# Splitting the last gathered v-row additions between VectorE and TensorE, and moving the dense tiles' output norm earlier

A Trainium2 kernel in raw Bass, reviewed for correctness before it was run.

## The reference

~~~python
import math
import jax, jax.numpy as jnp
from jax import lax
import numpy as np
D_MODEL = 1024
BATCH = 1
SEQ = 512
DEPTH = 1
MIX_WIDTH = D_MODEL
SGU_WIDTH = MIX_WIDTH // 2
SGU_HEADS = 4
SGU_HEAD_DIM = SGU_WIDTH // SGU_HEADS
SGU_CHUNK = 128
RET_WIDTH = MIX_WIDTH - SGU_WIDTH
RET_HEADS = 4
RET_HEAD_DIM = RET_WIDTH // RET_HEADS
RET_CHUNK = 128
ROPE_BASE = 10000.0
IN_WIDTH = 2 * SGU_WIDTH + 4 * RET_WIDTH
IN_SPLITS = (SGU_WIDTH, 2 * SGU_WIDTH, 2 * SGU_WIDTH + RET_WIDTH,
             2 * SGU_WIDTH + 2 * RET_WIDTH, 2 * SGU_WIDTH + 3 * RET_WIDTH)
PEER_HEADS = 8
PEER_N_KEYS = 128
PEER_N_EXPERTS = PEER_N_KEYS * PEER_N_KEYS
PEER_TOPK = 16
PEER_QUERY_DIM = 256
PEER_KEY_DIM = PEER_QUERY_DIM // 2
PEER_TOKEN_BLOCK = 128
LN_EPS = 1e-5
GN_EPS = 1e-5
DEEPNORM_ALPHA = (2.0 * DEPTH) ** 0.25
DEEPNORM_BETA = (8.0 * DEPTH) ** -0.25
kernel_name = "hybrid_sgu_retention_peer_deepnorm"
def _layer_norm(x, w, b):
    xf = x.astype(jnp.float32)
    mu = xf.mean(-1, keepdims=True)
    var = jnp.square(xf - mu).mean(-1, keepdims=True)
    return ((xf - mu) * lax.rsqrt(var + LN_EPS) * w + b).astype(x.dtype)
def _rotary(x):
    s, dh = x.shape[1], x.shape[-1]
    half = dh // 2
    inv = ROPE_BASE ** (-jnp.arange(half, dtype=jnp.float32) / half)
    ang = jnp.arange(s, dtype=jnp.float32)[:, None] * inv[None, :]
    cos = jnp.cos(ang)[:, None, :]
    sin = jnp.sin(ang)[:, None, :]
    x1, x2 = x[..., :half], x[..., half:]
    return jnp.concatenate([x1 * cos - x2 * sin, x1 * sin + x2 * cos], -1).astype(x.dtype)
def _spatial_gating_group(u, v, ln_w, ln_b, w_s, b_s):
    u = jax.nn.gelu(u, approximate=False)
    v = _layer_norm(jax.nn.gelu(v, approximate=False), ln_w, ln_b)
    b, s, w = v.shape
    c = s // SGU_CHUNK
    vr = v.reshape(b, c, SGU_CHUNK, SGU_HEADS, SGU_HEAD_DIM)
    mixed = jnp.einsum('hlm,bcmhd->bclhd', w_s, vr) + b_s.T[None, None, :, :, None]
    return u * mixed.reshape(b, s, w).astype(u.dtype)
def _retention_one_direction(q, k, v, log_g, include_diag):
    b, h, s, dk = q.shape
    dv = v.shape[-1]
    L = RET_CHUNK
    c = s // L
    q = q.reshape(b, h, c, L, dk)
    k = k.reshape(b, h, c, L, dk)
    v = v.reshape(b, h, c, L, dv)
    pos = jnp.arange(L, dtype=jnp.float32)
    diff = pos[:, None] - pos[None, :]
    mask = (diff >= 0) if include_diag else (diff > 0)
    decay = jnp.where(mask[None], jnp.exp(jnp.maximum(diff, 0.0)[None] * log_g[:, None, None]), 0.0)
    scores = jnp.einsum('bhcld,bhcmd->bhclm', q, k) * decay[None, :, None]
    o_inner = jnp.einsum('bhclm,bhcmv->bhclv', scores, v)
    k_w = jnp.exp((L - 1 - pos)[None, :] * log_g[:, None])
    chunk_state = jnp.einsum('bhcld,bhclv->bhcdv', k * k_w[None, :, None, :, None], v)
    g_chunk = jnp.exp(L * log_g)[:, None, None]
    def step(state, s_c):
        return g_chunk * state + s_c, state
    _, prev = lax.scan(step, jnp.zeros_like(chunk_state[:, :, 0]), jnp.moveaxis(chunk_state, 2, 0))
    prev = jnp.moveaxis(prev, 0, 2)
    q_w = jnp.exp((pos + 1.0)[None, :] * log_g[:, None])
    o_cross = jnp.einsum('bhcld,bhcdv->bhclv', q * q_w[None, :, None, :, None], prev)
    return (o_inner + o_cross).reshape(b, h, s, dv)
def _retention_group(q, k, v, g, decay_fwd, decay_bwd, gn_w):
    b, s, _ = q.shape
    out_dtype = q.dtype
    q = _rotary(q.reshape(b, s, RET_HEADS, RET_HEAD_DIM))
    k = _rotary(k.reshape(b, s, RET_HEADS, RET_HEAD_DIM)) * (RET_HEAD_DIM ** -0.5)
    v = v.reshape(b, s, RET_HEADS, RET_HEAD_DIM)
    q, k, v = (t.transpose(0, 2, 1, 3) for t in (q, k, v))
    lg_f = jax.nn.log_sigmoid(decay_fwd.astype(jnp.float32))
    lg_b = jax.nn.log_sigmoid(decay_bwd.astype(jnp.float32))
    o_f = _retention_one_direction(q, k, v, lg_f, True)
    flip = lambda t: jnp.flip(t, axis=2)
    o_b = flip(_retention_one_direction(flip(q), flip(k), flip(v), lg_b, False))
    o = (o_f + o_b).transpose(0, 2, 1, 3).astype(jnp.float32)
    mu = o.mean(-1, keepdims=True)
    var = jnp.square(o - mu).mean(-1, keepdims=True)
    on = ((o - mu) * lax.rsqrt(var + GN_EPS)).reshape(b, s, RET_WIDTH) * gn_w
    return (jax.nn.silu(g.astype(jnp.float32)) * on).astype(out_dtype)
def _peer(h, w_q, sub_keys, u_tab, v_tab):
    b, s, d = h.shape
    q = (h @ w_q).reshape(b, s, PEER_HEADS, 2, PEER_KEY_DIM)
    scores = jnp.einsum('bshpd,hpnd->bshpn', q, sub_keys)
    top_s, top_i = lax.top_k(scores, PEER_TOPK)
    cand_s = top_s[..., 0, :, None] + top_s[..., 1, None, :]
    cand_i = top_i[..., 0, :, None] * PEER_N_KEYS + top_i[..., 1, None, :]
    cand_s = cand_s.reshape(b, s, PEER_HEADS, PEER_TOPK * PEER_TOPK)
    cand_i = cand_i.reshape(b, s, PEER_HEADS, PEER_TOPK * PEER_TOPK)
    best_s, best_pos = lax.top_k(cand_s, PEER_TOPK)
    expert_idx = jnp.take_along_axis(cand_i, best_pos, axis=-1)
    gates = jax.nn.softmax(best_s.astype(jnp.float32), axis=-1)
    n_blocks = (b * s) // PEER_TOKEN_BLOCK
    n_sel = PEER_HEADS * PEER_TOPK
    xb = h.reshape(n_blocks, PEER_TOKEN_BLOCK, d)
    ib = expert_idx.reshape(n_blocks, PEER_TOKEN_BLOCK, n_sel)
    gb = gates.reshape(n_blocks, PEER_TOKEN_BLOCK, n_sel).astype(h.dtype)
    def block(args):
        xt, it, gt = args
        act = jax.nn.gelu(jnp.einsum('td,ted->te', xt, u_tab[it]), approximate=False)
        return jnp.einsum('te,ted->td', gt * act, v_tab[it])
    out = lax.map(block, (xb, ib, gb))
    return out.reshape(b, s, d)
def setup_inputs(seed: int = 0) -> dict:
    key = jax.random.key(seed)
    ks = jax.random.split(key, 20)
    f32 = jnp.float32
    nrm = lambda k, shape, scale: jax.random.normal(k, shape, f32) * scale
    base_decay = jnp.asarray(np.log(2.0 ** (5.0 + np.arange(RET_HEADS)) - 1.0), f32)
    return {
        "x": jax.random.normal(ks[0], (BATCH, SEQ, D_MODEL), f32),
        "w_in": nrm(ks[1], (DEPTH, D_MODEL, IN_WIDTH), D_MODEL ** -0.5),
        "sgu_ln_w": 1.0 + nrm(ks[2], (DEPTH, SGU_WIDTH), 0.02),
        "sgu_ln_b": nrm(ks[3], (DEPTH, SGU_WIDTH), 0.02),
        "sgu_w_s": nrm(ks[4], (DEPTH, SGU_HEADS, SGU_CHUNK, SGU_CHUNK), SGU_CHUNK ** -0.5),
        "sgu_b": 1.0 + nrm(ks[5], (DEPTH, SGU_HEADS, SGU_CHUNK), 0.02),
        "ret_decay_fwd": base_decay[None] + nrm(ks[6], (DEPTH, RET_HEADS), 0.05),
        "ret_decay_bwd": base_decay[None] + nrm(ks[7], (DEPTH, RET_HEADS), 0.05),
        "ret_gn_w": 1.0 + nrm(ks[8], (DEPTH, RET_WIDTH), 0.02),
        "w_out": nrm(ks[9], (DEPTH, MIX_WIDTH, D_MODEL), DEEPNORM_BETA * MIX_WIDTH ** -0.5),
        "ln1_w": 1.0 + nrm(ks[10], (DEPTH, D_MODEL), 0.02),
        "ln1_b": nrm(ks[11], (DEPTH, D_MODEL), 0.02),
        "peer_w_q": nrm(ks[12], (DEPTH, D_MODEL, PEER_HEADS * PEER_QUERY_DIM), D_MODEL ** -0.5),
        "peer_sub_keys": nrm(ks[13], (DEPTH, PEER_HEADS, 2, PEER_N_KEYS, PEER_KEY_DIM), PEER_KEY_DIM ** -0.5),
        "peer_u": nrm(ks[14], (DEPTH, PEER_N_EXPERTS, D_MODEL), D_MODEL ** -0.5),
        "peer_v": nrm(ks[15], (DEPTH, PEER_N_EXPERTS, D_MODEL), DEEPNORM_BETA),
        "ln2_w": 1.0 + nrm(ks[16], (DEPTH, D_MODEL), 0.02),
        "ln2_b": nrm(ks[17], (DEPTH, D_MODEL), 0.02),
    }
def reference(x, w_in, sgu_ln_w, sgu_ln_b, sgu_w_s, sgu_b, ret_decay_fwd, ret_decay_bwd, ret_gn_w,
              w_out, ln1_w, ln1_b, peer_w_q, peer_sub_keys, peer_u, peer_v, ln2_w, ln2_b):
    for l in range(DEPTH):
        proj = x @ w_in[l]
        a_u, a_v, r_q, r_k, r_v, r_g = jnp.split(proj, IN_SPLITS, axis=-1)
        a_out = _spatial_gating_group(a_u, a_v, sgu_ln_w[l], sgu_ln_b[l], sgu_w_s[l], sgu_b[l])
        r_out = _retention_group(r_q, r_k, r_v, r_g, ret_decay_fwd[l], ret_decay_bwd[l], ret_gn_w[l])
        mixed = jnp.concatenate([a_out, r_out], axis=-1) @ w_out[l]
        h = _layer_norm(DEEPNORM_ALPHA * x + mixed, ln1_w[l], ln1_b[l])
        ffn = _peer(h, peer_w_q[l], peer_sub_keys[l], peer_u[l], peer_v[l])
        x = _layer_norm(DEEPNORM_ALPHA * h + ffn, ln2_w[l], ln2_b[l])
    return x
_drawn_inputs = setup_inputs
def setup_inputs(seed=0):
    import zlib
    import numpy as np
    out = dict(_drawn_inputs(seed))
    spreads = {}
    factors = {'sgu_ln_w': 3.209,
     'sgu_ln_b': 3.275,
     'sgu_b': 3.139,
     'ret_gn_w': 3.358,
     'ln2_w': 2.855,
     'ln2_b': 2.874}
    for name, (base, spread) in spreads.items():
        noise = np.random.default_rng([zlib.crc32(name.encode()), seed]).standard_normal(out[name].shape)
        drawn = base * np.exp(spread * noise) if base else spread * noise
        out[name] = __import__('jax').numpy.asarray(drawn.astype(out[name].dtype))
    for name, factor in factors.items():
        out[name] = (out[name] * factor).astype(out[name].dtype)
    return out
~~~

## The kernel before

This version passed the check below.

Parts that the change does not touch are left out, as marked.

~~~python
import numpy as np
import concourse.bass as bass
from concourse import mybir
from contextlib import ExitStack
P = 128
SEQ, D = 512, 1024
NT = SEQ // P
KC = D // P
GW = 512
HEADS = 4
PH, TOPK, NK = 8, 16, 128
RING = 6
TILE0 = 4
GATHERED = 2
GUNITS = GATHERED * PH
DENSE = (NT - GATHERED) * P
HALF = NK // 2
DRING = 8
FILL = list(range(16, HALF)) + list(range(16))
ROWS = GUNITS * TOPK
GROUPS = DENSE // 8
LAG = 2 * TOPK
ROUND_ROW = (80, 140)
def products_after(n):
    return [k for k in range(HALF // 2) if n == ROUND_ROW[1] + 1 + k * 15 // 8]
def chosen_before(n):
    units = []
    if n == 0:
        units.append(1)
    if n % TOPK == 2 and n // TOPK + 2 < GUNITS:
        units.append(n // TOPK + 2)
    if n >= 8 and (n - 8) % 3 == 0 and (n - 8) // 3 < DENSE // P * PH:
        units.append(GUNITS + (n - 8) // 3)
    return units
BATCH = 4
WIDE = 4
PAIRS = WIDE * TOPK + (TOPK - WIDE) * WIDE
HEAD_ORDER = list(range(TILE0, PH)) + list(range(TILE0))
ALPHA = 2.0 ** 0.25
EPS = 1e-5
SCALE = float(P) ** -0.5
STRIP = 2 * SEQ - P
NEG = -3.0e38
PIECES = 2
GATE_SCALE = 2.0 ** 14
GV, GU, GQ, GK, GRV, GG = range(6)
GROUP_COL = {GV: 512, GU: 0, GQ: 1024, GK: 1536, GRV: 2048, GG: 2560}
WRING = 4
WPART = 4
# ... lines 50 to 182 left out
def layer(nc, x, w_in, sgu_ln_w, sgu_ln_b, sgu_w_s, sgu_b, decay_fwd, decay_bwd, gn_w, w_out, ln1_w, ln1_b,
# ... lines 184 to 189 left out
    ALU, ACT = mybir.AluOpType, mybir.ActivationFunctionType
    AX = mybir.AxisListType
    JOBS, USED, FRONT = static_jobs()
    BANK = {(kind,) + arg: (b, n) for kind, arg, _, b, n in JOBS}
    ctx = ExitStack()
    with ctx:
        def sb(name, shape, dt=f32):
            return ctx.enter_context(nc.sbuf_tensor(name, shape, dt))
        def sem(name):
            return ctx.enter_context(nc.semaphore(name))
        def parts(name, shape):
            with nc.sbuf_tensor(name, shape, f32r) as view:
# ... lines 202 to 223 left out
        S = pool_mem[:, 0:8192]
# ... lines 225 to 228 left out
        X = pool_mem[:, 4096:20480].rearrange("p (i n) -> p i n", i=HALF)
# ... lines 230 to 241 left out
        ahead, behind = (mix1[:, 2048 + 1024 * i:2048 + 1024 * i + STRIP] for i in range(2))
        acc_rows = [y[:, t * D:(t + 1) * D] for t in range(GATHERED)]
        qh0 = y[:, 2 * D:2 * D + 512].rearrange("p (s q n) -> p s q n", s=2, q=2)
        qh = mix1[:, D:3 * D].rearrange("p (s q n) -> p s q n", s=2, q=2)
# ... lines 246 to 248 left out
        wsT = wr[:, 0:512].rearrange("p (h n) -> p h n", h=HEADS)
        ropet = wr[:, 512:1024].rearrange("p (t a n) -> p t a n", t=NT, a=2)
        xT1 = xT[:, :, :].rearrange("p k n -> p (k n)")
        hT = xT1.rearrange("p (a k n) -> p a k n", a=2, k=KC)
        dring = [wr[:, :], y[:, 2048:3072], xT1[:, 0:1024], xT1[:, 1024:2048]] + [rows[:, s, :] for s in (6, 7, 14, 15)]
        ohj = y[:, 3072:4096].bitcast(f16).rearrange("p (b q n t) -> p b q n t", b=2, q=2, t=4)
        lookd = y[:, 3072:4096].bitcast(bf16)
        ohi = sb("ohi", [P, 2, 2, PIECES, HALF, 4], f16)
        grid = sb("grid", [P, NK, 4], f16)
        table = sb("table", [P, TOPK, TOPK], bf16)
        work = sb("work", [P, 512])
        lookg = work[:, 0:256].bitcast(bf16)
        eqi = [work[:, 256 * k:256 * k + 256].bitcast(f16).rearrange("p (q n t) -> p q n t", q=2, t=4)
               for k in range(2)]
        ident = sb("ident", [P, P])
        iota = sb("iota", [P, NK])
        dec = sb("dec", [P, 10, 2 * HEADS])
        st = sb("st", [P, 8, 6])
        mv = sb("mv", [P, 8, 2])
        nw = sb("nw", [P, 4, 8])
        top = sb("top", [P, 2, TOPK])
        topi = sb("topi", [P, BATCH + 1, 2, TOPK], u32)
        pos = sb("pos", [P, BATCH + 1, TOPK], u32)
        posab = sb("posab", [P, BATCH, 2, TOPK], u32)
        topb = sb("topb", [P, BATCH, 2, TOPK, 4], bf16)
        posb = sb("posb", [P, BATCH, 2, TOPK], bf16)
        pick = sb("pick", [P, 2, TOPK])
        best = sb("best", [P, GUNITS, TOPK])
        idx = sb("idx", [P, GUNITS, TOPK], i32)
        negmax = sb("negmax", [P, GUNITS])
        esum = sb("esum", [P, GUNITS])
        rsum = sb("rsum", [P, GUNITS])
        dots = sb("dots", [P, 4, TOPK])
        wgt = sb("wgt", [P, 2, TOPK])
        sel = sb("sel", [P, 2, 2, PH, TOPK])
        gated = sb("gated", [P, 2 * PH, TOPK])
# ... lines 285 to 288 left out
        ps = ctx.enter_context(nc.psum_tensor("ps", [P, 8, 512], f32))
# ... lines 290 to 314 left out
        s_wqd = sem("wq_used")
        s_qh, s_sc = sem("query_ready"), sem("key_scores_ready")
        s_qh0, s_sc0 = sem("query0_ready"), sem("key_scores0_ready")
        s_best, s_exp = sem("best_ready"), sem("exp_ready")
        s_idx = sem("indices_ready")
        s_u = [sem(f"urow_gathered{s}") for s in range(RING)]
        s_v = [sem(f"vrow_gathered{s}") for s in range(RING)]
        s_dot, s_gel, s_vadd = sem("dots_done"), sem("gelu_ready"), sem("vrows_added")
        s_blk = [sem(f"block_loaded{s}") for s in range(DRING)]
        s_even, s_vblkd = sem("even_block_used"), sem("v_block_used")
        s_chosen, s_off, s_dexp = sem("dense_chosen"), sem("offsets_ready"), sem("dense_exp_ready")
        s_gates, s_selT = sem("gates_ready"), sem("selT_ready")
        s_oh = sem("onehots_ready")
        s_act, s_wgtd = sem("dense_gelu_ready"), sem("dense_weights_ready")
        s_gx, s_gl = sem("gate_matrix_ready"), sem("dense_gelu_in_psum")
        s_vdone = sem("experts_added")
        s_ln2, s_out = sem("output_ready"), sem("output_stored")
        peer_u2, peer_v2 = peer_u[0], peer_v[0]
        w_in3 = w_in[0].rearrange("(k p) n -> p k n", p=P)
        w_out3 = w_out[0].rearrange("(k p) n -> p k n", p=P)
        w_q3 = w_q[0].rearrange("(k p) n -> p k n", p=P)
        out3 = out[0].rearrange("(t p) n -> p t n", p=P)
        def w_low(engine, g, c):
            ks = slice(c * KC // WPART, (c + 1) * KC // WPART)
            return engine.tensor_tensor(w_lo(g)[:, ks, :], w_full(g)[:, ks, :], w_hi(g)[:, ks, :].bitcast(f32),
                                        ALU.subtract)
        block = ctx.enter_context(nc.Block())
        @block.sync
        def _(sp):
            def load_group(g, parts=range(WPART)):
                if g >= 2:
                    sp.wait_ge(s_wdone, g - 1)
                c0, n = GROUP_COL[g], KC // WPART
                for c in parts:
                    sp.dma_start(w_full(g)[:, c * n:(c + 1) * n, :], w_in3[:, c * n:(c + 1) * n, c0:c0 + GW]
                                 ).then_inc(s_w[g % 2][c], 16)
            def load_x(t):
                sp.dma_start(xh[:, t * D:(t + 1) * D], x[0, t * P:(t + 1) * P, :]).then_inc(s_x[t], 16)
            load_x(0)
            load_group(GV, (0,))
            load_x(1)
            load_group(GV, (1, 2, 3))
            sp.dma_start(dec[:, 0, 0:HEADS], decay_fwd[0].partition_broadcast(P)).then_inc(s_dec, 16)
            sp.dma_start(dec[:, 0, HEADS:], decay_bwd[0].partition_broadcast(P)).then_inc(s_dec, 16)
            for t in range(2, NT):
                load_x(t)
            for i, row in enumerate((sgu_ln_w[0], sgu_ln_b[0], gn_w[0], sgu_b[0].rearrange("h l -> (h l)"))):
                sp.dma_start(gains[:, i, :], row.partition_broadcast(P)).then_inc(s_gain, 16)
            load_group(GU)
            sp.dma_start(ws_raw, sgu_w_s[0].rearrange("h l m -> l h m")).then_inc(s_ws, 16)
            sp.dma_start(keys_raw, sub_keys[0].rearrange("h q n d -> n (h q) d")).then_inc(s_keys, 16)
            load_group(GQ)
            sp.dma_start(ropet[:], rope).then_inc(s_rope, 16)
            load_group(GK)
            sp.dma_start(lnp[:, 0, :], ln1_w[0].partition_broadcast(P)).then_inc(s_ln, 16)
            sp.dma_start(lnp[:, 1, :], ln1_b[0].partition_broadcast(P)).then_inc(s_ln, 16)
            load_group(GRV)
            load_group(GG)
            sp.wait_ge(s_wdone, 6)
            for half in range(2):
                sp.dma_start(wring[:, 2 + half, :, :], w_out3[:, :, half * GW:(half + 1) * GW]
                             ).then_inc(s_wo[half], 16)
            for t in range(NT):
                load_x(t)
            sp.wait_ge(s_scored, 1)
            for n, h in enumerate(list(range(TILE0)) + HEAD_ORDER):
                if n >= 2:
                    sp.wait_ge(s_wqd, n - 1)
                sp.dma_start(wq[:, n % 2, :, :], w_q3[:, :, h * 256:(h + 1) * 256]).then_inc(s_wq[n % 2], 16)
            def load_block(b):
                r, n = divmod(b, 2 * HALF)
                if b == 1:
                    sp.wait_ge(s_sc0, TILE0)
                elif b == 2:
                    sp.wait_ge(s_wqd, TILE0 + PH)
                elif b >= DRING:
                    r0, n0 = divmod(b - DRING, 2 * HALF)
                    if n0 >= HALF:
                        sp.wait_ge(s_vblkd, r0 * HALF + n0 - HALF + 1)
                    elif n0 % 2 == 0:
                        sp.wait_ge(s_even, (r0 * HALF + n0) // 2 + 1)
                    else:
                        bank, used_ = BANK["act", r0, n0 // 2]
                        sp.wait_ge(full[bank], used_ + 1)
                if n < HALF:
                    src = u_blocks[r * HALF + (FILL[n] if r == 0 else n)]
                else:
                    e0 = (r * HALF + n - HALF) * NK
                    src = peer_v2[e0:e0 + NK, :]
                sp.dma_start(dring[b % DRING], src).then_inc(s_blk[b % DRING], 16)
            for b in range(2 * HALF):
                load_block(b)
            sp.wait_ge(s_best, PH)
            sp.dma_start(lnp2[:, 0, :], ln2_w[0].partition_broadcast(P)).then_inc(s_ln, 16)
            sp.dma_start(lnp2[:, 1, :], ln2_b[0].partition_broadcast(P)).then_inc(s_ln, 16)
            for b in range(2 * HALF, 4 * HALF):
                load_block(b)
            for t in range(GATHERED, NT):
                for half in range(2):
                    sp.wait_ge(s_ln2, 2 * t + half + 1)
                    c = half * 512
                    sp.dma_start(out3[:, t, c:c + 512], xh[:, t * D + c:t * D + c + 512]).then_inc(s_out, 16)
            sp.wait_ge(s_out, 32 * NT)
        @block.gpsimd
        def _(pool):
            nc.gpsimd.memset(ident[:], 0.0).then_inc(s_const, 1)
            nc.gpsimd.iota(iota[:], pattern=[[1, NK]], base=0, channel_multiplier=0,
                           allow_small_or_imprecise_dtypes=True).then_inc(s_const, 1)
            pool.wait_ge(s_const, 2)
            nc.gpsimd.affine_select(out=ident[:], in_=ident[:], compare_op=ALU.not_equal, fill=1.0, base=0,
                                    pattern=[[-1, P]], channel_multiplier=1).then_inc(s_const, 1)
            for g in range(GU, GG + 1):
                for c in range(WPART):
                    pool.wait_ge(s_whi, WPART * g + c + 1)
                    w_low(nc.gpsimd, g, c).then_inc(s_wlo, 1)
                if g == GK:
                    pool.wait_ge(s_mix, HEADS)
                    nc.gpsimd.iota(ahead, pattern=[[1, STRIP]], base=-(SEQ - P), channel_multiplier=-1,
                                   allow_small_or_imprecise_dtypes=True).then_inc(s_const, 1)
            pool.wait_ge(s_gain, 64)
            for t in range(NT):
                pool.wait_ge(s_gate, t + 1)
                nc.gpsimd.tensor_tensor(gate[:, t, :], gate[:, t, :], gains[:, 2, :], ALU.mult).then_inc(s_gg, 1)
            pool.wait_ge(s_gg, NT)
            for h in range(HEADS):
                pool.wait_ge(s_norm, h + 1)
                o = rnorm[:, h, :].rearrange("p (c n) -> p c n", c=NT)
                nc.gpsimd.tensor_tensor(o, o, gate[:, :, h * P:(h + 1) * P], ALU.mult).then_inc(s_rn, 1)
            pool.wait_ge(s_rT, HEADS)
            def gather_u(n):
                u, e = divmod(n, TOPK)
                if e == 0:
                    pool.wait_ge(s_idx, u + 1)
                if n >= RING:
                    pool.wait_ge(s_dot, n - RING + 1)
                nc.gpsimd.indirect_dma_start(urow[n % RING], None, peer_u2,
                                             bass.IndirectOffsetOnAxis(ap=idx[:, u, e:e + 1], axis=0)
                                             ).then_inc(s_u[n % RING], 16)
            def gather_v(n):
                u, e = divmod(n, TOPK)
                if n == 0:
                    pool.wait_ge(s_wdone, 8)
                if n >= RING:
                    pool.wait_ge(s_vadd, n - RING + 1)
                nc.gpsimd.indirect_dma_start(vrow[n % RING], None, peer_v2,
                                             bass.IndirectOffsetOnAxis(ap=idx[:, u, e:e + 1], axis=0)
                                             ).then_inc(s_v[n % RING], 16)
            for n in range(ROWS + LAG):
                if n < ROWS:
                    gather_u(n)
                if n >= LAG:
                    gather_v(n - LAG)
        @block.scalar
        def _(act):
            A = nc.scalar
            def copy(dst, src):
                return A.activation(dst, src, ACT.Copy)
            def exps(u):
                act.wait_ge(s_best, u + 1)
                A.activation(best[:, u, :], best[:, u, :], ACT.Exp, bias=negmax[:, u:u + 1],
                             accum_out=esum[:, u:u + 1]).then_inc(s_exp, 1)
            act.wait_ge(s_const, 3)
            A.activation(dots[:, 0, 0:1], ident[:, 0:1], ACT.Gelu)
            for kind, arg, by, b, n in JOBS:
                if kind == "scale":
                    t = arg[0]
                    act.wait_ge(s_h, 2 * t + 2)
                    A.activation(acc_rows[t], xh[:, t * D:(t + 1) * D], ACT.Copy, scale=ALPHA).then_inc(s_y, 1)
                    continue
                if kind == "gelu":
# ... lines 485 to 507 left out
                elif kind == "gv":
                    A.activation(vln[:, arg[0], :], bank, ACT.Gelu).then_inc(free[b], 1)
                    A.drain().then_inc(s_gv, 1)
                elif kind == "wsT":
                    copy(wsT[:], bank4).then_inc(free[b], 1)
                    A.drain().then_inc(s_wsT, 1)
                elif kind == "gu":
                    A.activation(mixT[:, arg[0], :], bank, ACT.Gelu).then_inc(free[b], 1)
                    A.drain().then_inc(s_gu, 1)
                    if arg[0] == 3:
                        act.wait_ge(s_adec, 1)
                        A.activation(dec[:, 3, :], dec[:, 2, :], ACT.Exp, scale=-1.0).then_inc(s_edec, 1)
                elif kind == "qkT":
                    w, t = arg
                    copy(qkT[:, w, :, t * P:(t + 1) * P], bank4).then_inc(free[b], 1)
                    A.drain().then_inc(s_qkT, 1)
                elif kind == "rv":
                    copy(rv[:, arg[0], :], bank).then_inc(free[b], 1)
                    A.drain().then_inc(s_rv, 1)
                    if arg[0] == 3:
                        for h in range(HEADS):
                            act.wait_ge(s_z, h + 1)
                            A.activation(strip[:, h, :], strip[:, h, :], ACT.Exp).then_inc(s_strip, 1)
                elif kind == "rg":
                    A.activation(gate[:, arg[0], :], bank, ACT.Silu).then_inc(free[b], 1)
                    A.drain().then_inc(s_gate, 1)
                elif kind == "rT":
                    copy(mixT[:, 4 + arg[0], :], bank).then_inc(free[b], 1)
                    A.drain().then_inc(s_rT, 1)
                elif kind == "hT":
                    t, half = arg
                    copy(hT[:, t // 2, 4 * half:4 * half + 4, (t % 2) * P:(t % 2 + 1) * P], bank4).then_inc(free[b], 1)
                    A.drain().then_inc(s_hT, 1)
                elif kind == "query0":
                    h = arg[0]
                    copy(qh0[:, h % 2, :, :], bank4[:, 0:2, :]).then_inc(free[b], 1)
                    A.drain().then_inc(s_qh0, 1)
                elif kind == "keys0":
                    h = arg[0]
                    copy(S4[:, 0, 2 * h:2 * h + 2, :], bank4[:, 0:2, :]).then_inc(free[b], 1)
                    A.drain().then_inc(s_sc0, 1)
                elif kind == "query":
                    n_, p = arg
                    t0 = 0 if HEAD_ORDER[n_] >= TILE0 else 1
                    copy(qh[:, n_ % 2, p, t0 * P:], bank[:, t0 * P:]).then_inc(free[b], 1)
                    A.drain().then_inc(s_qh, 1)
                elif kind == "keys":
                    n_, p = arg
                    h = HEAD_ORDER[n_]
                    t0 = 0 if h >= TILE0 else 1
                    copy(S4[:, t0:, 2 * h + p, :], bank4[:, t0:, :]).then_inc(free[b], 1)
                    A.drain().then_inc(s_sc, 1)
                elif kind == "act" and arg[0] == 0:
                    n_ = arg[1]
# ... lines 562 to 566 left out
                    A.activation(X[:, i:i + 2, :], bank.rearrange("p (i n) -> p i n", i=2), ACT.Gelu
                                 ).then_inc(free[b], 1)
                    if n_ == HALF // 2 - 1:
                        A.drain().then_inc(s_act, 1)
                elif kind == "act":
                    A.activation(bank, bank, ACT.Gelu).then_inc(s_gl, 1)
                elif kind == "gate":
                    n_ = arg[1]
                    A.activation(X[:, :, 8 * n_:8 * n_ + 8], bank.rearrange("p (t i) -> p i t", t=8), ACT.Copy,
                                 scale=1.0 / GATE_SCALE).then_inc(free[b], 1)
                    if n_ == GROUPS - 1:
                        A.drain().then_inc(s_gx, 1)
                elif kind == "selT":
                    a = arg[0]
                    copy(selT[:, 0:2, a * P:(a + 1) * P], bank4[:, 0:2, :])
                    copy(gateT[0][:, a * P:(a + 1) * P], bank4[:, 2, :]).then_inc(free[b], 1)
                    A.drain().then_inc(s_selT, 1)
            for t in range(GATHERED):
                for half in range(2):
                    act.wait_ge(s_ln2, 2 * t + half + 1)
                    c = half * 512
                    act.dma_start(out3[:, t, c:c + 512], acc_rows[t][:, c:c + 512]).then_inc(s_out, 16)
        @block.vector
        def _(dve):
            V = nc.vector
            fence = V.drain
            def rstd(var, n, post=None):
                v, r, a = nw[:, 0, 0:n], nw[:, 3, 0:n], nw[:, 1, 0:n]
                if n == 1:
                    neg_half = st[:, 7, 0:1]
                half = nw[:, 2, 0:n].bitcast(i32)
                fence()
                V.tensor_scalar(v, var, EPS, None, ALU.add)
# ... lines 600 to 616 left out
                return r
            def layer_norm(z, w, b, done=None, known=0):
                width = z.shape[-1]
                n = width // 512
# ... lines 621 to 668 left out
            for kind, arg, by, b, n in JOBS[:FRONT]:
                if kind == "wsT":
# ... lines 671 to 675 left out
                    for t in range(NT):
                        dve.wait_ge(s_gv, t + 1)
                        layer_norm(vln[:, t, :], gains[:, 0, :], gains[:, 1, :]).then_inc(s_vln, 1)
                if kind == "rv" and arg[0] == 0:
                    decay_strips()
# ... lines 681 to 683 left out
                if kind == "norm":
# ... lines 685 to 687 left out
                    for g in (h - 1, h):
                        b_ = BANK["read", g][0]
                        for c in range(NT):
                            i = NT * (g % 2) + c
                            last = V.tensor_scalar(rnorm[:, g, c * P:(c + 1) * P], ps[:, b_, c * P:(c + 1) * P],
                                                   mv[:, i, 0:1], r[:, i:i + 1], ALU.subtract, ALU.mult)
                        last.then_inc(free[b_], 1)
                        fence().then_inc(s_norm, 1)
                if by != "dve" or kind == "outA":
# ... lines 697 to 700 left out
                if kind == "xT":
# ... lines 702 to 704 left out
                    V.tensor_tensor(xlo[:, t, ks, :], bank4, xhi[:, ks, t * P:(t + 1) * P].bitcast(f32),
                                    ALU.subtract).then_inc(free[b], 1)
                    fence().then_inc(s_xT, 1)
                elif kind == "keysT":
                    q = arg[0]
                    V.tensor_copy(keysT[:, 4 * q:4 * q + 4, :], bank4).then_inc(free[b], 1)
                    fence().then_inc(s_keysT, 1)
                elif kind == "mix":
                    h = arg[0]
                    bias = gains[:, 3, h * P:(h + 1) * P].unsqueeze(1).broadcast_to([P, NT, P])
                    t4 = tmp[:, h, :].rearrange("p (c n) -> p c n", c=NT)
                    V.tensor_tensor(t4, bank4, bias, ALU.add).then_inc(free[b], 1)
                    dve.wait_ge(s_gu, h + 1)
                    fence()
                    V.tensor_tensor(mixT[:, h, :], mixT[:, h, :], tmp[:, h, :], ALU.mult).then_inc(s_mix, 1)
                elif kind == "qk":
# ... lines 721 to 733 left out
                    V.tensor_tensor(a4[:, :, 0:64], x2, sn, ALU.mult)
                    V.tensor_tensor(a4[:, :, 64:128], x1, sn, ALU.mult).then_inc(free[b], 1)
                    fence()
                    V.tensor_tensor(r4[:, :, 0:64], r4[:, :, 0:64], a4[:, :, 0:64], ALU.subtract)
                    V.tensor_tensor(r4[:, :, 64:128], r4[:, :, 64:128], a4[:, :, 64:128], ALU.add)
                    fence().then_inc(s_rot, 1)
                elif kind == "score":
# ... lines 741 to 744 left out
                    V.scalar_tensor_tensor(prob[h % 2][:, m, :], bank, SCALE, strip[:, h, c0:c0 + SEQ],
                                           ALU.mult, ALU.mult).then_inc(free[b], 1)
                    fence().then_inc(s_prob, 1)
                elif kind == "read":
# ... lines 749 to 755 left out
            def residual(t, half):
# ... lines 757 to 760 left out
                z = xh[:, t * D + half * 512:t * D + half * 512 + 512]
                V.scalar_tensor_tensor(z, z, ALPHA, ps[:, b, :], ALU.mult, ALU.add).then_inc(free[b], 1)
            def first_norm(t, known=0):
                fence()
                layer_norm(xh[:, t * D:(t + 1) * D], lnp[:, 0, :], lnp[:, 1, :], s_h, known).then_inc(s_h, 1)
            def top16(src, values, index, spare):
                V.max(values[:, 0:8], src)
                fence()
# ... lines 769 to 868 left out
            def product_row(n):
                u, e = divmod(n, TOPK)
                dve.wait_ge(s_u[n % RING], 16 * (1 + n // RING))
                V.tensor_tensor_reduce(out=urow[n % RING], in0=urow[n % RING],
                                       in1=xh[:, u // PH * D:(u // PH + 1) * D], scale=1.0, scalar=0.0,
                                       op0=ALU.mult, op1=ALU.add, accum_out=dots[:, u % 4, e:e + 1]).then_inc(s_dot, 1)
            def weights(u):
                dve.wait_ge(s_exp, u + 1)
                V.reciprocal(rsum[:, u:u + 1], esum[:, u:u + 1])
                fence()
                dve.wait_ge(s_gel, u + 1)
                V.scalar_tensor_tensor(wgt[:, u % 2, :], dots[:, u % 4, :], rsum[:, u:u + 1], best[:, u, :],
                                       ALU.mult, ALU.mult)
                fence()
            def add_row(n):
                u, e = divmod(n, TOPK)
                t = u // PH
                if n == 0:
                    dve.wait_ge(s_y, GATHERED)
                if e == 0:
                    weights(u)
                dve.wait_ge(s_v[n % RING], 16 * (1 + n // RING))
                V.scalar_tensor_tensor(acc_rows[t], vrow[n % RING], wgt[:, u % 2, e:e + 1], acc_rows[t],
                                       ALU.mult, ALU.add).then_inc(s_vadd, 1)
                fence()
            def both(part, width):
                return part.unsqueeze(1).broadcast_to([P, 2, width, 4])
            def spread(row, n, width):
                return selT[:, row, 8 * n:8 * n + 8].rearrange("p (q t) -> p q t", q=2).unsqueeze(2).broadcast_to(
                    [P, 2, width, 4])
            def first_key(r, n):
                V.tensor_tensor(eqi[n % 2], spread(0, n, HALF), both(grid[:, r * HALF:(r + 1) * HALF, :], HALF),
                                ALU.is_equal)
            def gate_rows(r, n):
                g = r * GROUPS + n
                if n + 1 < GROUPS:
                    first_key(r, n + 1)
                if r == 1 and n >= 2:
                    b, used_ = BANK["gate", r, n - 2]
                    dve.wait_ge(full[b], used_ + 1)
# ... lines 909 to 924 left out
            def dense_weights(n):
                b, used_ = BANK["gate", 0, n]
                dve.wait_ge(full[b], used_ + 1)
                if n == 0:
                    dve.wait_ge(s_act, 1)
                x3 = X[:, :, 8 * n:8 * n + 8]
                V.scalar_tensor_tensor(x3, ps[:, b, :].rearrange("p (t i) -> p i t", t=8), 1.0 / GATE_SCALE, x3,
                                       ALU.mult, ALU.mult).then_inc(free[b], 1)
            def gated_gelu(n):
                b, _ = BANK["act", 1, n]
                if n == 0:
                    dve.wait_ge(s_gx, 1)
                dve.wait_ge(s_gl, n + 1)
                x3 = X[:, 2 * n:2 * n + 2, :]
                V.tensor_tensor(x3, ps[:, b, :].rearrange("p (i n) -> p i n", i=2), x3, ALU.mult).then_inc(free[b], 1)
            def finish(z):
                return layer_norm(z, lnp2[:, 0, :], lnp2[:, 1, :], s_ln2)
            V.tensor_copy(grid[:], iota[:].unsqueeze(2).broadcast_to([P, NK, 4]))
            V.tensor_copy(table[:], iota[:, 0:TOPK].unsqueeze(2).broadcast_to([P, TOPK, TOPK]))
            dve.wait_ge(s_ln, 32)
            residual(0, 0)
            fence()
            V.bn_stats(st[:, 0, :], xh[:, 0:512])
            residual(0, 1)
            first_norm(0, known=1)
            residual(1, 0)
            residual(1, 1)
            first_norm(1)
            choose_gathered(0)
            residual(2, 0)
            residual(2, 1)
# ... lines 956 to 959 left out
            for n in range(ROWS + LAG):
# ... lines 961 to 969 left out
                for r in range(2):
                    if n == ROUND_ROW[0] and r == 0:
                        dve.wait_ge(s_selT, 2)
                        gate_pieces()
                    if n == ROUND_ROW[r]:
                        first_key(r, 0)
                        fence()
                        for g in range(GROUPS):
                            gate_rows(r, g)
                            if g and r == 0:
                                dense_weights(g - 1)
                        if r == 0:
                            dense_weights(GROUPS - 1)
                            fence().then_inc(s_wgtd, 1)
                for k in products_after(n):
                    gated_gelu(k)
                if n < ROWS:
                    product_row(n)
                if n >= LAG:
                    add_row(n - LAG)
                if n == PH * TOPK + LAG:
                    dve.wait_ge(s_ln, 64)
                    finish(acc_rows[0]).then_inc(s_ln2, 1)
                    fence()
            finish(acc_rows[1]).then_inc(s_ln2, 1)
            fence()
            dve.wait_ge(s_vdone, 1)
            for a in range(2):
                t = GATHERED + a
                z = xh[:, t * D:(t + 1) * D]
                for c in (0, 512):
                    V.scalar_tensor_tensor(z[:, c:c + 512], z[:, c:c + 512], ALPHA, acc[a][:, c:c + 512],
                                           ALU.mult, ALU.add)
                fence()
                finish(z).then_inc(s_ln2, 1)
                fence()
        @block.tensor
        def _(pe):
            T = nc.tensor
            def product(dst, lhs, rhs, n):
                for i in range(n):
                    last = T.matmul(dst, lhs(i), rhs(i), start=(i == 0), stop=(i == n - 1))
                return last
            def project(dst, g, first, x_of, w_of, x_left=True):
                xs, ws = (lambda k: x_of(xhi4, k), lambda k: x_of(xlo, k)), (w_hi(g), w_lo(g))
                for n, (xp, wp) in enumerate(((0, 0), (1, 0), (0, 1))):
                    for k in range(KC):
                        if first and k % (KC // WPART) == 0 and n != 1:
                            c = k * WPART // KC
                            if n == 0:
                                pe.wait_ge(s_whi, WPART * g + c + 1)
# ... lines 1021 to 1039 left out
            for kind, arg, by, b, n in JOBS:
                if kind in ("split", "norm", "scale", "gelu", "gates"):
                    continue
                if kind == "expert":
# ... lines 1044 to 1046 left out
                    if i % 2 == 0 and r == 1:
                        b, n = BANK["act", 1, i // 2]
                        pe.wait_ge(free[b], n + 1)
                    if i == 0 and r == 0:
                        for b in range(4):
                            pe.wait_ge(free[b], USED[b])
                    rows_v = block_of(r, HALF + i)
                    for a in range(2):
# ... lines 1055 to 1060 left out
                if n and not (kind == "out" and arg[0] < 2):
                    pe.wait_ge(free[b], n)
                bank = ps[:, b, :]
                bank4 = bank.rearrange("p (c n) -> p c n", c=4)
# ... lines 1065 to 1198 left out
                elif kind == "selT":
# ... lines 1200 to 1203 left out
                    last = T.transpose(bank4[:, 2, :], gated[:, a * PH:(a + 1) * PH, :].rearrange("p h k -> p (h k)"),
                                       ident[:])
                elif kind == "gate":
                    r, n_ = arg
                    g = r * GROUPS + n_
                    pe.wait_ge(s_oh, g + 1)
                    for t in range(8):
                        for c in range(PIECES):
                            last = T.matmul(bank[:, t * HALF:(t + 1) * HALF], ohj[:, g % 2, t // 4, :, t % 4],
                                            ohi[:, g % 2, t // 4, c, :, t % 4],
                                            start=(c == 0), stop=(c == PIECES - 1))
                last.then_inc(full[b], 1)
                if kind == "query0" or (kind == "query" and arg[1] == 1):
                    T.drain().then_inc(s_wqd, 1)
                if used:
                    T.drain().then_inc(s_wdone, 1)
                if kind == "out" and arg == (NT - 1, 1):
                    T.drain().then_inc(s_wdone, 2)
                if kind == "score" and arg == (HEADS - 1, NT - 1):
                    T.drain().then_inc(s_scored, 1)
            T.drain().then_inc(s_vdone, 1)
_INS = ["x", "w_in", "sgu_ln_w", "sgu_ln_b", "sgu_w_s", "sgu_b", "ret_decay_fwd", "ret_decay_bwd", "ret_gn_w",
        "w_out", "ln1_w", "ln1_b", "peer_w_q", "peer_sub_keys", "peer_u", "peer_v", "ln2_w", "ln2_b"]
def kernel(**inputs):
    import numpy as _np
    import concourse.bacc as _bacc
    from concourse import mybir as _mybir
    from concourse.bass_utils import run_bass_kernel_spmd as _run
    nc = _bacc.Bacc("TRN2", target_bir_lowering=False, num_devices=1, dynamic_dma_scratch_size=8192)
    arrays, args = {}, []
    for name in _INS:
        a = _np.ascontiguousarray(inputs[name])
        arrays[f"in_{name}_dram"] = a
        args.append(nc.dram_tensor(f"in_{name}_dram", a.shape, _mybir.dt.from_np(a.dtype), kind="ExternalInput").ap())
    half = P // 2
    inv = _np.float32(10000.0) ** (-_np.arange(half, dtype=_np.float32) / _np.float32(half))
    ang = _np.arange(SEQ, dtype=_np.float32)[:, None] * inv[None, :].astype(_np.float32)
# ... lines 1241 to 1243 left out
    args.append(nc.dram_tensor("rope_dram", table.shape, _mybir.dt.float32, kind="ExternalInput").ap())
    blocks = _np.ascontiguousarray(inputs["peer_u"][0].reshape(NK, NK, KC, P).transpose(0, 3, 2, 1))
    arrays["u_blocks_dram"] = blocks
    args.append(nc.dram_tensor("u_blocks_dram", blocks.shape, _mybir.dt.float32, kind="ExternalInput").ap())
    out = nc.dram_tensor("out_dram", (1, SEQ, D), _mybir.dt.float32, kind="ExternalOutput").ap()
# ... lines 1249 to 1252 left out
~~~

## The change

The change shortens VectorE's tail after the last u-row product. A third of the last 32 gathered v rows are added by TensorE: ScalarE builds a diagonal matrix from each row's gate weight, TensorE accumulates diagonal times row in PSUM banks 4 and 5, and `add_sums` folds the result into tile 1. The final residual and norm of the two dense tiles move into the tail of the row loop under a semaphore of their own, so that their work and stores overlap the remaining gathers.

~~~diff
--- before.py
+++ after.py
@@ -19,8 +19,10 @@
 FILL = list(range(16, HALF)) + list(range(16))
 ROWS = GUNITS * TOPK
 GROUPS = DENSE // 8
 LAG = 2 * TOPK
+ADDED_BY_PE = [n for n in range(ROWS - LAG, ROWS) if n % 3 == 2]
+DENSE_AT = {ROWS + 6: 0, ROWS + 14: 1}
 ROUND_ROW = (80, 140)
 def products_after(n):
     return [k for k in range(HALF // 2) if n == ROUND_ROW[1] + 1 + k * 15 // 8]
 def chosen_before(n):
@@ -260,8 +262,9 @@
         lookg = work[:, 0:256].bitcast(bf16)
         eqi = [work[:, 256 * k:256 * k + 256].bitcast(f16).rearrange("p (q n t) -> p q n t", q=2, t=4)
                for k in range(2)]
         ident = sb("ident", [P, P])
+        diag = [xT1[:, 3072 + k * P:3072 + (k + 1) * P] for k in range(2)]
         iota = sb("iota", [P, NK])
         dec = sb("dec", [P, 10, 2 * HEADS])
         st = sb("st", [P, 8, 6])
         mv = sb("mv", [P, 8, 2])
@@ -326,9 +329,10 @@
         s_gates, s_selT = sem("gates_ready"), sem("selT_ready")
         s_oh = sem("onehots_ready")
         s_act, s_wgtd = sem("dense_gelu_ready"), sem("dense_weights_ready")
         s_gx, s_gl = sem("gate_matrix_ready"), sem("dense_gelu_in_psum")
-        s_vdone = sem("experts_added")
+        s_vdone, s_dense = sem("experts_added"), sem("dense_output_ready")
+        s_wpe, s_diag, s_padd = sem("weights_for_diagonals"), sem("diagonal_ready"), sem("vrows_added_by_pe")
         s_ln2, s_out = sem("output_ready"), sem("output_stored")
         peer_u2, peer_v2 = peer_u[0], peer_v[0]
         w_in3 = w_in[0].rearrange("(k p) n -> p k n", p=P)
         w_out3 = w_out[0].rearrange("(k p) n -> p k n", p=P)
@@ -410,9 +414,9 @@
             for b in range(2 * HALF, 4 * HALF):
                 load_block(b)
             for t in range(GATHERED, NT):
                 for half in range(2):
-                    sp.wait_ge(s_ln2, 2 * t + half + 1)
+                    sp.wait_ge(s_dense, 2 * (t - GATHERED) + half + 1)
                     c = half * 512
                     sp.dma_start(out3[:, t, c:c + 512], xh[:, t * D + c:t * D + c + 512]).then_inc(s_out, 16)
             sp.wait_ge(s_out, 32 * NT)
         @block.gpsimd
@@ -453,10 +457,12 @@
             def gather_v(n):
                 u, e = divmod(n, TOPK)
                 if n == 0:
                     pool.wait_ge(s_wdone, 8)
-                if n >= RING:
-                    pool.wait_ge(s_vadd, n - RING + 1)
+                if n - RING in ADDED_BY_PE:
+                    pool.wait_ge(s_padd, ADDED_BY_PE.index(n - RING) + 1)
+                elif n >= RING:
+                    pool.wait_ge(s_vadd, n - RING + 1 - sum(row < n - RING for row in ADDED_BY_PE))
                 nc.gpsimd.indirect_dma_start(vrow[n % RING], None, peer_v2,
                                              bass.IndirectOffsetOnAxis(ap=idx[:, u, e:e + 1], axis=0)
                                              ).then_inc(s_v[n % RING], 16)
             for n in range(ROWS + LAG):
@@ -580,8 +586,15 @@
                     a = arg[0]
                     copy(selT[:, 0:2, a * P:(a + 1) * P], bank4[:, 0:2, :])
                     copy(gateT[0][:, a * P:(a + 1) * P], bank4[:, 2, :]).then_inc(free[b], 1)
                     A.drain().then_inc(s_selT, 1)
+            act.wait_ge(s_vdone, 1)
+            for k, row in enumerate(ADDED_BY_PE):
+                u, e = divmod(row, TOPK)
+                act.wait_ge(s_wpe, u - (ROWS - LAG) // TOPK + 1)
+                if k >= 2:
+                    act.wait_ge(s_padd, k - 1)
+                A.activation(diag[k % 2], ident[:], ACT.Copy, scale=wgt[:, u % 2, e:e + 1]).then_inc(s_diag, 1)
             for t in range(GATHERED):
                 for half in range(2):
                     act.wait_ge(s_ln2, 2 * t + half + 1)
                     c = half * 512
@@ -886,8 +899,10 @@
                 if n == 0:
                     dve.wait_ge(s_y, GATHERED)
                 if e == 0:
                     weights(u)
+                    if n >= ROWS - LAG:
+                        fence().then_inc(s_wpe, 1)
                 dve.wait_ge(s_v[n % RING], 16 * (1 + n // RING))
                 V.scalar_tensor_tensor(acc_rows[t], vrow[n % RING], wgt[:, u % 2, e:e + 1], acc_rows[t],
                                        ALU.mult, ALU.add).then_inc(s_vadd, 1)
                 fence()
@@ -936,8 +951,24 @@
                     dve.wait_ge(s_gx, 1)
                 dve.wait_ge(s_gl, n + 1)
                 x3 = X[:, 2 * n:2 * n + 2, :]
                 V.tensor_tensor(x3, ps[:, b, :].rearrange("p (i n) -> p i n", i=2), x3, ALU.mult).then_inc(free[b], 1)
+            def finish_dense(a):
+                dve.wait_ge(s_vdone, 1)
+                t = GATHERED + a
+                z = xh[:, t * D:(t + 1) * D]
+                for c in (0, 512):
+                    V.scalar_tensor_tensor(z[:, c:c + 512], z[:, c:c + 512], ALPHA, acc[a][:, c:c + 512],
+                                           ALU.mult, ALU.add)
+                fence()
+                layer_norm(z, lnp2[:, 0, :], lnp2[:, 1, :], s_dense).then_inc(s_dense, 1)
+                fence()
+            def add_sums():
+                dve.wait_ge(s_padd, len(ADDED_BY_PE))
+                for half in range(2):
+                    c = slice(half * 512, (half + 1) * 512)
+                    V.tensor_tensor(acc_rows[1][:, c], ps[:, 4 + half, :], acc_rows[1][:, c], ALU.add)
+                fence()
             def finish(z):
                 return layer_norm(z, lnp2[:, 0, :], lnp2[:, 1, :], s_ln2)
             V.tensor_copy(grid[:], iota[:].unsqueeze(2).broadcast_to([P, NK, 4]))
             V.tensor_copy(table[:], iota[:, 0:TOPK].unsqueeze(2).broadcast_to([P, TOPK, TOPK]))
@@ -984,26 +1015,18 @@
                 for k in products_after(n):
                     gated_gelu(k)
                 if n < ROWS:
                     product_row(n)
-                if n >= LAG:
+                if n >= LAG and n - LAG not in ADDED_BY_PE:
                     add_row(n - LAG)
+                if n in DENSE_AT:
+                    finish_dense(DENSE_AT[n])
                 if n == PH * TOPK + LAG:
                     dve.wait_ge(s_ln, 64)
                     finish(acc_rows[0]).then_inc(s_ln2, 1)
                     fence()
+            add_sums()
             finish(acc_rows[1]).then_inc(s_ln2, 1)
-            fence()
-            dve.wait_ge(s_vdone, 1)
-            for a in range(2):
-                t = GATHERED + a
-                z = xh[:, t * D:(t + 1) * D]
-                for c in (0, 512):
-                    V.scalar_tensor_tensor(z[:, c:c + 512], z[:, c:c + 512], ALPHA, acc[a][:, c:c + 512],
-                                           ALU.mult, ALU.add)
-                fence()
-                finish(z).then_inc(s_ln2, 1)
-                fence()
         @block.tensor
         def _(pe):
             T = nc.tensor
             def product(dst, lhs, rhs, n):
@@ -1221,8 +1244,17 @@
                     T.drain().then_inc(s_wdone, 2)
                 if kind == "score" and arg == (HEADS - 1, NT - 1):
                     T.drain().then_inc(s_scored, 1)
             T.drain().then_inc(s_vdone, 1)
+            for b in (4, 5):
+                pe.wait_ge(free[b], USED[b])
+            for k, row in enumerate(ADDED_BY_PE):
+                pe.wait_ge(s_v[row % RING], 16 * (1 + row // RING))
+                pe.wait_ge(s_diag, k + 1)
+                for half in range(2):
+                    T.matmul(ps[:, 4 + half, :], diag[k % 2], vrow[row % RING][:, half * 512:(half + 1) * 512],
+                             start=(k == 0), stop=(k == len(ADDED_BY_PE) - 1))
+                T.drain().then_inc(s_padd, 1)
 _INS = ["x", "w_in", "sgu_ln_w", "sgu_ln_b", "sgu_w_s", "sgu_b", "ret_decay_fwd", "ret_decay_bwd", "ret_gn_w",
         "w_out", "ln1_w", "ln1_b", "peer_w_q", "peer_sub_keys", "peer_u", "peer_v", "ln2_w", "ln2_b"]
 def kernel(**inputs):
     import numpy as _np
~~~

## The check

The check is the build for the chip, then a run in the instruction-level simulator with its race detector on. The run must end, and the outputs must be finite and agree with the reference within bounds. The ways it can end:

A. it passes
B. a data race: two accesses to the same memory (SBUF, PSUM or DRAM) that nothing orders, a PSUM bank conflict among them
C. a semaphore race: a wait that different increments can meet, or an increment or clear that is not ordered with a wait and can change what the wait sees
D. deadlock or hang: instructions wait on each other for ever, whether the build finds the cycle, the simulator stops, or the run times out
E. NaN or inf turns up in an output or on the way
F. wrong values: finite, but they differ from the reference by more than the check allows
G. a read of memory that was never written or still holds another tile's data, or an access out of bounds
H. the build refuses the kernel: no space, an operand or instruction that the hardware rules do not allow, or a check of the builder such as low-precision accumulation
I. the chip stops the program with an error

## The review, before the run

**Constants.** `GUNITS` = 16, `ROWS` = 256, `LAG` = 32, so `ROWS - LAG` = 224. `ADDED_BY_PE` holds n in 224..255 with n % 3 == 2: 224, 227, 230, 233, 236, 239, 242, 245, 248, 251, 254, eleven rows. Row 224 is u = 14, e = 0, the first row of a unit. Row 240, the first of unit 15, is not in the list.

**Least trusted place: `weights(u)` inside `add_row`.** The weights of a unit are computed only under `if e == 0: weights(u)` in `add_row`, and the new `fence().then_inc(s_wpe, 1)` sits in the same branch. The loop now calls `add_row` only when `n - LAG not in ADDED_BY_PE`. At n = 256 the call for row 224 is skipped, so `weights(14)` never runs. Two things follow.
- `wgt[:, 0, :]` still holds unit 12's weights when rows 225, 226, 228 and 229 are added.
- `s_wpe` is raised only by row 240, so its final value is 1. ScalarE waits `u - 14 + 1`, which is 1 for unit 14 and 2 for unit 15. The value 2 never arrives.

**A cycle closes before that.**
- ScalarE's diagonal for row 224 waits `s_wpe` >= 1, which only VectorE's `add_row(240)` at n = 272 can supply.
- TensorE waits `s_diag` >= 1, so `s_padd` stays 0.
- Pool's `gather_v(230)` has 230 - 6 = 224 in the list and waits `s_padd` >= 1. Pool is in order, so `gather_v(231)` is never issued.
- VectorE adds rows 225, 226, 228 and 229, skips 230, runs `finish_dense(0)` at n = 262, then blocks in `add_row(231)` on `s_v[3]`. It never reaches row 240.

VectorE waits on Pool, Pool on TensorE, TensorE on ScalarE, and ScalarE on VectorE. The stale weights would give wrong values, but the run stops before any comparison.

**Could something else be reported first?**
- `diag` lies in columns 3072..3327 of `xT1`, inside `hT[:, 1]`, which the dense products read. ScalarE waits `s_vdone`, raised by a TensorE drain after all experts, before writing. Safe.
- Reuse of `diag[k % 2]` waits `s_padd` >= k - 1, that is, row k - 2 finished. Safe.
- Banks 4 and 5: TensorE waits `free[b]` >= `USED[b]` before its first write, and `add_sums` waits for all eleven `s_padd`. The two halves are separate groups in separate banks. The PSUM page's rule that `first_mm` clears a whole bank therefore does no harm.
- `gather_v` counts: for n = 229 the wait is `s_vadd` >= 224, with no listed row below 223, which is correct. Later waits subtract the listed rows below n - 6, also correct.
- `finish_dense` waits `s_vdone` before reading `acc[a]`, and `lnp2` was awaited at n = 160. The preceding `add_row(229)` ends in a fence. Dense work does not depend on the tail rows, so `s_vdone` arrives.
- `s_dense` rises twice per dense tile, matching SP's waits of 1 to 4. `s_ln2` still reaches 4 for tiles 0 and 1. `s_out` still totals 128.
- Dtypes and space: `xT1` and the row ring are already plain targets of fp32 SP loads, the matmul output is 512 fp32 columns, and no SBUF is added. Nothing here gives the build a reason to refuse.
- Uninitialised reads: `wgt[:, 0, :]` was written by earlier even units, so the stale read is finite.

Nothing new executed before the stall appears unordered.

Chances: A 2%, B 3%, C 2%, D 88%, E 0%, F 3%, G 1%, H 1%, I 0%.
Forecast: D

## The result

The version deadlocked.

~~~text
DeadlockException: Deadlock detected!
simulate(): machine quiescent with 16 timeline(s) still parked — deadlock:
  core 0 I-11914: parked on DeviceAcquire { device: Engine { engine: PE, component: WAIT_STAGE }, role: OTHER, parts: DeviceParts { mask: 65535, mode: 0 } }
  core 0 I-11914: parked on SemWait { wait: SyncWait { sync_type: semaphore, id: 214, ant_name: Some("diagonal_ready"), wait_mode: sem_ge_imm, wait_value: Some(1), wait_reg: None }, receive_overhead_ns: 29 }
  core 0 I-11915: parked on DeviceAcquire { device: Engine { engine: PE, component: WAIT_STAGE }, role: OTHER, parts: DeviceParts { mask: 65535, mode: 0 } }
  core 0 I-11916: parked on DeviceAcquire { device: Engine { engine: PE, component: WAIT_STAGE }, role: OTHER, parts: DeviceParts { mask: 65535, mode: 0 } }
  core 0 I-2663: parked on SemWait { wait: SyncWait { sync_type: semaphore, id: 215, ant_name: Some("vrows_added_by_pe"), wait_mode: sem_ge_imm, wait_value: Some(1), wait_reg: None }, receive_overhead_ns: 8 }
  core 0 I-3350: parked on SemWait { wait: SyncWait { sync_type: semaphore, id: 213, ant_name: Some("weights_for_diagonals"), wait_mode: sem_ge_imm, wait_value: Some(1), wait_reg: None }, receive_overhead_ns: 8 }
  core 0 I-3352: parked on DeviceAcquire { device: Engine { engine: Activation, component: WAIT_STAGE }, role: OTHER, parts: DeviceParts { mask: 65535, mode: 0 } }
  core 0 I-3354: parked on DeviceAcquire { device: Engine { engine: Activation, component: WAIT_STAGE }, role: OTHER, parts: DeviceParts { mask: 65535, mode: 0 } }
  core 0 I-639: parked on SemWait { wait: SyncWait { sync_type: semaphore, id: 212, ant_name: Some("dense_output_ready"), wait_mode: sem_ge_imm, wait_value: Some(3), wait_reg: None }, receive_overhead_ns: 0 }
  core 0 I-7190: parked on SemWait { wait: SyncWait { sync_type: semaphore, id: 185, ant_name: Some("vrow_gathered3"), wait_mode: sem_ge_imm, wait_value: Some(624), wait_reg: None }, receive_overhead_ns: 7 }
  core 0 I-7191: parked on DeviceAcquire { device: Engine { engine: DVE, component: WAIT_STAGE }, role: OTHER, parts: DeviceParts { mask: 65535, mode: 0 } }
  Core 0: PE waits for ACT, ACT waits for DVE, DVE waits for PL, PL waits for PE.
  Core 0: PE is stuck at I-11914 (Matmult, kernel.py:1254): diagonal_ready (Sem214) is 0 and must be >= 1. ACT I-3350 (Activation, kernel.py:596) would add 1, but ACT is stuck at it; 10 more instructions would add to it.
[cut]
~~~

## The repair

A later version passed the same check. Against the failing version:

~~~diff
--- before.py
+++ after.py
@@ -14,19 +14,19 @@
 GATHERED = 2
 GUNITS = GATHERED * PH
 DENSE = (NT - GATHERED) * P
 HALF = NK // 2
 DRING = 8
 FILL = list(range(16, HALF)) + list(range(16))
 ROWS = GUNITS * TOPK
 GROUPS = DENSE // 8
 LAG = 2 * TOPK
-ADDED_BY_PE = [n for n in range(ROWS - LAG, ROWS) if n % 3 == 2]
+ADDED_BY_PE = [n for n in range(ROWS - LAG, ROWS) if n % 3 == 1]
 DENSE_AT = {ROWS + 6: 0, ROWS + 14: 1}
 ROUND_ROW = (80, 140)
 def products_after(n):
     return [k for k in range(HALF // 2) if n == ROUND_ROW[1] + 1 + k * 15 // 8]
 def chosen_before(n):
     units = []
     if n == 0:
         units.append(1)
     if n % TOPK == 2 and n // TOPK + 2 < GUNITS:
~~~

## Why

**The lines.** `ADDED_BY_PE = [n for n in range(ROWS - LAG, ROWS) if n % 3 == 2]` runs over 224..255 and picks eleven rows, starting with 224. Row 224 is unit 14, entry 0. The loop now reads `if n >= LAG and n - LAG not in ADDED_BY_PE:`, so `add_row(224)` is never called. But `add_row` is also the only caller of `weights(u)` in the printed code, under `if e == 0:`, and the new `fence().then_inc(s_wpe, 1)` sits in that branch. Skipping the addition of row 224 therefore also skips the weights of unit 14 and the first increment of `s_wpe`.

**Code order on each engine.**
- ScalarE: the first diagonal, row 224, waits `s_wpe` >= 1 before it raises `s_diag`.
- TensorE: row 224's matmuls wait `s_diag` >= 1 and come before the first `s_padd` increment.
- Pool: `gather_v(230)` waits `s_padd` >= 1, because 230 - 6 = 224 is in the list. It comes before `gather_v(231)`.
- VectorE: `add_row(231)` comes before `add_row(240)`. Row 240 is the first row of unit 15, is not in the list, and is the only row left that raises `s_wpe`.

So TensorE waits for ScalarE, ScalarE for VectorE, VectorE for Pool, and Pool for TensorE. The tool prints the same ring.

**The numbers in the message.**
- `vrow_gathered3` must be 624 = 16 * 39, so n // 6 = 38 and n % 6 = 3, which is row 231.
- `dense_output_ready` is waited for at 3, which is SP's wait for tile 3, half 0. `finish_dense(0)` at trip 262 had given its two increments; trip 270 was never reached.
- `diagonal_ready` has one stuck producer and "10 more instructions", which is the eleven listed rows.

**Faults hidden behind the stall (not run separately).** Rows 225, 226, 228 and 229 were added with whatever `wgt[:, 0, :]` held, the weights of unit 12. Row 240 would bring `s_wpe` only to 1, while the diagonals of unit 15 wait for 2.

**The repair.** The one changed line takes `n % 3 == 1`: 226, 229, 232, 235, 238, 241, 244, 247, 250, 253. Ten rows remain. Neither 224 nor 240 is among them, so VectorE calls `add_row` for both, `weights(14)` and `weights(15)` run, and `s_wpe` reaches 1 and then 2. The increment for unit 14 comes at row 224, before any wait on a row held by TensorE. Pool's first wait on `s_padd` moves to `gather_v(232)`, for row 226, whose diagonal needs only that first increment of `s_wpe`, besides `s_vdone`.

This cures the fault and also removes the stale weights. The code still depends on an unstated rule that no first row of a unit may be in the list. Residue 0 would break it, since 240 % 3 = 0 (not run). Calling `weights(u)` and raising `s_wpe` on the same trips but outside the skipped call would remove the dependence (not run).

The `finish_dense` move, `s_dense`, the `gather_v` subtraction, the `diag` buffers, banks 4 and 5 and `add_sums` are unchanged by the repair and have nothing to do with the fault.

**Not settled.** No run shows the outputs of the failing version, so the effect of the stale weights on the values is read from the code only.

## On a chip

The chip would hang too: the four engines wait on semaphores that only each other's later instructions raise. This rests on the code, and on the Trainium skill's page "Debugging Trainium Hangs", which names an unsatisfiable set of semaphore waits as a usual cause of a hang. No chip run is shown.

## The review in hindsight

The review was right in the letter and in the mechanism. The deciding step was to list the eleven rows, note that 224 is "u = 14, e = 0", and then ask what else the skipped `add_row` call did besides the addition. That led to `weights(u)` and the lone `s_wpe` increment.

It then placed each waiter by its own row: Pool at `gather_v(230)`, VectorE at `add_row(231)` on `s_v[3]`, with `finish_dense(0)` already done. The tool's 624 on `vrow_gathered3` and 3 on `dense_output_ready` confirm these positions. It also saw that the stale weights would stay hidden behind the stall.

One safety line went further than the printed code. It said the row ring is already a plain target of fp32 SP loads, but the `dring` line shows this only for `rows` slots 6, 7, 14 and 15, and the definition of `vrow` is left out. The forecast did not depend on it.

## What to carry to other kernels

When a change makes a loop skip some calls of a helper, list what else the helper does on particular trips: setup for a group, semaphore increments, fences. Write out the skipped indices as numbers and check them against those trips, here the first row of each unit. Then count the increments that remain against the largest value waited for, and check that each remaining increment comes, in its engine's order, before any wait that depends on it.
